# A change to a kernel

A Trainium2 kernel in Tile. Each change is traced through the code before it is run; then its result is given, and at the end why.

## The inputs

From the reference program:

~~~python
D_MODEL = 1024
BATCH = 1
SEQ = 512
DEPTH = 2
N_MIXERS = 2
EXPAND = 2
D_INNER = EXPAND * D_MODEL
M_HEADS = 4
M_HEAD_DIM = D_INNER // M_HEADS
CONV_WIDTH = 4
G_HEADS = 4
G_KEY_DIM = D_INNER // 2
G_KEY_HEAD = G_KEY_DIM // G_HEADS
G_VAL_HEAD = D_INNER // G_HEADS
G_GATE_RANK = 16
G_GATE_TAU = 16.0
G_IN_WIDTH = 2 * G_KEY_DIM + 2 * D_INNER + G_GATE_RANK
CHUNK = 64
NORM_EPS = 1e-6
N_MLSTM_LAYERS = (DEPTH + 1) // 2
N_GLA_LAYERS = DEPTH // 2
kernel_name = 'hybrid_mlstm_gla_sandwich'
_drawn_inputs = setup_inputs
def setup_inputs(seed: int = 0) -> dict:
    key = jax.random.key(seed)
    ks = jax.random.split(key, 24)
    nA, nB, E, D = N_MLSTM_LAYERS, N_GLA_LAYERS, D_INNER, D_MODEL
    def nrm(k, shape, scale=1.0):
        return jax.random.normal(k, shape, jnp.float32) * scale
    f_bias = jnp.linspace(3.0, 6.0, M_HEADS, dtype=jnp.float32)[None, :] + nrm(ks[10], (nA, M_HEADS), 0.1)
    i_bias = nrm(ks[11], (nA, M_HEADS), 0.1)
    return {
        'x': nrm(ks[0], (BATCH, SEQ, D)),
        'pre_norm_w': 1.0 + nrm(ks[1], (DEPTH, D), 0.02),
        'post_norm_w': 1.0 + nrm(ks[2], (DEPTH, D), 0.02),
        'm_w_in': nrm(ks[3], (nA, D, 2 * E), D ** -0.5),
        'm_conv_w': nrm(ks[4], (nA, CONV_WIDTH, E), CONV_WIDTH ** -0.5),
        'm_conv_b': nrm(ks[5], (nA, E), 0.02),
        'm_wq': nrm(ks[6], (nA, M_HEADS, M_HEAD_DIM, M_HEAD_DIM), M_HEAD_DIM ** -0.5),
        'm_wk': nrm(ks[7], (nA, M_HEADS, M_HEAD_DIM, M_HEAD_DIM), M_HEAD_DIM ** -0.5),
        'm_wv': nrm(ks[8], (nA, M_HEADS, M_HEAD_DIM, M_HEAD_DIM), M_HEAD_DIM ** -0.5),
        'm_w_gate': nrm(ks[9], (nA, 3 * E, 2 * M_HEADS), 0.1 * (3 * E) ** -0.5),
        'm_b_gate': jnp.concatenate([i_bias, f_bias], axis=-1),
        'm_norm_w': 1.0 + nrm(ks[12], (nA, E), 0.02),
        'm_skip': 1.0 + nrm(ks[13], (nA, E), 0.02),
        'm_w_out': nrm(ks[14], (nA, E, D), E ** -0.5),
        'g_w_in': nrm(ks[15], (nB, D, G_IN_WIDTH), D ** -0.5),
        'g_w_gate_up': nrm(ks[16], (nB, G_GATE_RANK, G_KEY_DIM), G_GATE_RANK ** -0.5),
        'g_b_gate': nrm(ks[17], (nB, G_KEY_DIM), 0.1),
        'g_norm_w': 1.0 + nrm(ks[18], (nB, E), 0.02),
        'g_w_out': nrm(ks[19], (nB, E, D), E ** -0.5),
    }
def setup_inputs(seed=0):
    import zlib
    import numpy as np
    out = dict(_drawn_inputs(seed))
    spreads = {}
    factors = {}
    for name, (base, spread) in spreads.items():
        noise = np.random.default_rng([zlib.crc32(name.encode()), seed]).standard_normal(out[name].shape)
        drawn = base * np.exp(spread * noise) if base else spread * noise
        out[name] = __import__('jax').numpy.asarray(drawn.astype(out[name].dtype))
    for name, factor in factors.items():
        out[name] = (out[name] * factor).astype(out[name].dtype)
    return out
~~~

## The kernel

This version passes the check below. Parts that the changes do not touch are left out, as marked.

~~~python
from contextlib import ExitStack
import numpy as np
import concourse.bass as bass
import concourse.tile as tile
from concourse import mybir
from concourse._compat import with_exitstack
F32 = mybir.dt.float32
F32R = mybir.dt.float32r
I32 = mybir.dt.int32
AF = mybir.ActivationFunctionType
ALU = mybir.AluOpType
AX = mybir.AxisListType
P = 128
T = 512
D = 1024
E = 2048
KD = D // P
KE = E // P
NH = 4
HT = 4
EPS = 1e-6
NEG = -1.0e30
OFF = [0, 512, 896, 1152]
WID = [512, 384, 256, 128]
SW = 1280
PV_PRE = 0
PV_POST = 16
PV_CW = 32
PV_CB = 96
PV_MNW = 112
PV_SKIP = 128
PV_GB = 144
PV_GNW = 152
PV_BI = 168
PV_BF = 169
NPV = 170
MAX_HALF = 32.0
NT2 = 63
LA = 2
def exact_scores(nc, A, G, qraw, kraw, sq, masks, tmps, pss, mm, lvl_masks):
    for i in range(2):
        nc.sync.dma_start(masks[i], lvl_masks[i])
    e, sc = tmps
    for h in range(NH):
        nc.vector.memset(A[h], 0.0)
        for lv, half in enumerate([256, 128, 64, 32, 16, 8, 4, 2, 1, 0]):
            for i in range(2):
# ... lines 48 to 53 left out
                nc.vector.tensor_sub(e.rearrange("p (b t) -> p b t", t=2 * half), gb,
                                     gb[:, :, half - 1:half].broadcast_to(list(gb.shape)))
                nc.scalar.activation(e, e, AF.Abs)
                nc.scalar.activation(e, e, AF.Exp, scale=-1.0 / 16)
                nc.vector.tensor_mul(sq[i], q, e)
                nc.vector.tensor_mul(sq[2 + i], k, e)
            if half >= P:
                for sb in range(4):
# ... lines 62 to 64 left out
                    t0 = s0 - s0 % (2 * half) + half
                    ps = pss[sb % 2]
                    for i in range(2):
                        mm(ps[:, 0:half], sq[2 + i][:, s0:s0 + P], sq[i][:, t0:t0 + half], i == 0, i == 1)
# ... lines 69 to 71 left out
            m = masks[(lv - 2) // 4][:, (lv - 2) % 4 * P:((lv - 2) % 4 + 1) * P]
            for sb in range(4):
                ps = pss[sb % 2]
                sl = slice(sb * P, (sb + 1) * P)
                for i in range(2):
                    mm(ps[:, 0:P], sq[2 + i][:, sl], sq[i][:, sl], i == 0, i == 1)
                nc.scalar.mul(sc[:, sl], ps[:, 0:P], 1.0 / 16)
                nc.vector.copy_predicated(A[h][:, OFF[sb]:OFF[sb] + P], m, sc[:, sl])
@with_exitstack
def tile_mlstm_gla(ctx, tc, xT, pvec, cst, wg, wvT, w_min, w_qk, w_v, w_mout,
                   w_gqk, w_gr, w_gu, w_gv, w_gz, w_gout, lvl_masks, outT):
    nc = tc.nc
    cp = ctx.enter_context(tc.tile_pool(name="cp", bufs=1))
    wp = ctx.enter_context(tc.tile_pool(name="wp", bufs=3))
    tp = ctx.enter_context(tc.tile_pool(name="tp", bufs=1))
    dp = ctx.enter_context(tc.tile_pool(name="dp", bufs=1, space=bass.MemoryType.DRAM))
    pp = ctx.enter_context(tc.tile_pool(name="pp", bufs=1, space=bass.MemoryType.PSUM))
    ctx.enter_context(tc.manual_schedule(engines={mybir.EngineType.PE, mybir.EngineType.Activation,
                                                  mybir.EngineType.DVE}))
    def t2(name, dt=F32):
        return tp.tile([P, T], dt, tag="t2", bufs=NT2, name=name)
    def t2s(name, n, dt=F32):
        return [t2(f"{name}{i}", dt) for i in range(n)]
    def t5(name, dt=F32):
        return tp.tile([P, SW], dt, tag="t5", bufs=7, name=name)
    def psum(name):
        return pp.tile([P, T], F32, tag="ps", bufs=8, name=name)
    def mm(out, lhsT, rhs, start, stop):
        nc.tensor.matmul(out, lhsT=lhsT, rhs=rhs, start=start, stop=stop)
    HALF = [slice(0, T // 2), slice(T // 2, T)]
    FULL = slice(0, T)
    table = [None]
    def use(name):
        if table[0] != name:
            nc.scalar.preload_act_table_set(name)
            table[0] = name
    LNEXP, SILU = "natural_log_exp_and_others", "silu_and_others"
    def split(hi, lo, src):
        nc.scalar.copy(hi, src)
        nc.vector.tensor_sub(lo, src, hi.bitcast(F32))
    jobs, laters, steps = [], [], []
    def job(fn, *srcs, n=1):
        jobs.append((fn, srcs, n))
    def later(k, fn):
        laters.append([k, fn])
    def load_raw(src):
        raw = wp.tile([P, 1024], F32, tag="raw", name="raw")
        nc.sync.dma_start(raw, src)
        return raw
    def split_chunk(raw, kind):
        if kind == "ring":
            hi = wp.tile([P, 1024], F32R, tag="whi", name="whi")
            lo = wp.tile([P, 1024], F32R, tag="wlo", name="wlo")
        elif kind == "keep":
            hi, lo = t5("khi", F32R)[:, 0:1024], t5("klo", F32R)[:, 0:1024]
        else:
            hi, lo = t2s("khi", 2, F32R), t2s("klo", 2, F32R)
            for i in range(2):
                split(hi[i], lo[i], raw[:, i * T:(i + 1) * T])
            return hi, lo
        split(hi, lo, raw)
        return [hi[:, 0:T], hi[:, T:]], [lo[:, 0:T], lo[:, T:]]
    def part(w, off, n):
        return w[off // T][:, off % T:off % T + n]
    def run_jobs():
        srcs = [x for _, ss, _ in jobs for x in ss]
        raws, ready, used = [], [], 0
        for fn, ss, n in jobs:
            used += len(ss)
            while len(ready) < min(used + LA, len(srcs)):
                while len(raws) < min(len(ready) + 3, len(srcs)):
                    raws.append(load_raw(srcs[len(raws)][0]))
                i = len(ready)
                ready.append(split_chunk(raws[i], srcs[i][1]))
            due = [x for x in laters if x[0] <= 1]
            for x in laters:
# ... lines 148 to 151 left out
            for _ in range(n):
                if steps:
                    steps.pop(0)()
            fn(*ready[used - len(ss):used])
        assert not steps and not laters
        jobs.clear()
    ring = lambda ap: (ap, "ring")
    keep = lambda ap: (ap, "keep")
    use(SILU)
    xt = t2s("x", KD)
    pv = cp.tile([P, NPV], F32, name="pv")
    nc.sync.dma_start(xt[0], xT[0:P])
    nc.sync.dma_start(pv, pvec)
    def col(i, rows=P):
        return pv[0:rows, i:i + 1]
    raw0 = []
    for k in range(1, KD):
        nc.sync.dma_start(xt[k], xT[k * P:(k + 1) * P])
        if k in (1, 5):
            raw0.append(load_raw(w_min[len(raw0)]))
    cs = cp.tile([P, 4 * P + 20], F32, name="cs")
    nc.scalar.dma_start(cs, cst)
    ident = cs[:, 0:P]
    ones_f = cs[:, P:2 * P]
    selg = cs[:, 3 * P:4 * P]
    csr = cp.tile([P, 3 * P + 20], F32R, name="csr")
    ident_r = csr[:, 0:P]
    ones_r = csr[:, P:2 * P]
    mneg_r = csr[:, 2 * P:3 * P]
    sel_r = csr[:, 3 * P:3 * P + 20]
    epst = cp.tile([P, 1], F32, name="epst")
    nc.vector.memset(epst, EPS)
    tiny = cp.tile([P, 1], F32, name="tiny")
    nc.vector.memset(tiny, 1e-37)
    def rstd_of(acc, n, sl=FULL):
        ps = psum("ssq")[:, sl]
        mm(ps, ones_f, acc[:, sl], True, True)
        rs = t2("rs")
        use(LNEXP)
        nc.scalar.activation(rs[:, sl], ps, AF.Ln, bias=epst, scale=1.0 / n)
        nc.scalar.activation(rs[:, sl], rs[:, sl], AF.Exp, scale=-0.5)
        return rs
    def add_square(acc, src, sl=FULL):
        sq = t2("sq")
        nc.scalar.square(sq[:, sl], src)
        if acc is None:
            return sq
        nc.vector.tensor_add(acc[:, sl], acc[:, sl], sq[:, sl])
        return acc
    def proj(ps, chunk, rhi, rlo, start=True, stop=True, sl=FULL):
        whi, wlo = chunk
        n = len(rhi)
        for k in range(n):
            wh, wl = part(whi, k * P, P), part(wlo, k * P, P)
            mm(ps, wh, rhi[k][:, sl], start and k == 0, False)
            mm(ps, wh, rlo[k][:, sl], False, False)
            mm(ps, wl, rhi[k][:, sl], False, stop and k == n - 1)
    def natural(pss, chunk, base, lhi, llo, total):
        whi, wlo = chunk
        for kk in range(2):
            k = base + kk
            wh, wl = whi[kk], wlo[kk]
            for st in range(4):
                tb = slice(st * P, (st + 1) * P)
                mm(pss[st], lhi[k][:, tb], wh, k == 0, False)
                mm(pss[st], lhi[k][:, tb], wl, False, False)
                mm(pss[st], llo[k][:, tb], wh, False, k == total - 1)
    ghi, glo = t2s("ghi", KD, F32R), t2s("glo", KD, F32R)
    first = []
    fps = [psum(f"u0{i}") for i in range(2)]
    def first_mm(i, k):
        (whi, wlo), ps = first[i], fps[i]
        wh, wl = part(whi, k * P, P), part(wlo, k * P, P)
        mm(ps, wh, ghi[k], k == 0, False)
        mm(ps, wh, glo[k], False, False)
        mm(ps, wl, ghi[k], False, k == KD - 1)
    accx = None
    for k in range(KD):
        nc.scalar.activation(ghi[k], xt[k], AF.Identity, scale=col(PV_PRE + k))
        nc.vector.scalar_tensor_tensor(glo[k], xt[k], col(PV_PRE + k), ghi[k].bitcast(F32),
                                       op0=ALU.mult, op1=ALU.subtract)
        if k in (1, 5):
            first.append(split_chunk(raw0[len(first)], "ring"))
        if k >= 1:
            for kk in ([0, 1] if k == 1 else [k]):
                first_mm(0, kk)
        if k >= 5:
            for kk in (range(6) if k == 5 else [k]):
                first_mm(1, kk)
    for k in range(KD):
        accx = add_square(accx, xt[k])
    nc.vector.tensor_copy(csr[:, 0:3 * P], cs[:, 0:3 * P])
    nc.vector.tensor_copy(csr[:, 3 * P:], cs[:, 4 * P:])
    wgs = t2("wgs")[:, 0:384].rearrange("p (a b) -> p a b", b=8)
    wgr = t2("wgr", F32R).rearrange("p (a b) -> p a b", b=16)
    wur = t2("wur", F32R)[:, 0:256].rearrange("p (a b) -> p a b", b=16)
    nc.scalar.dma_start(wgs, wg)
    hhi, hlo = t2s("hhi", KD, F32R), t2s("hlo", KD, F32R)
    uc_d = dp.tile([KE, P, T], F32, name="uc_d")
    gacc = psum("gacc")
    gcount = [0]
    def gate_add(w, hi, lo):
        for r in (hi, lo):
            mm(gacc[0:16, :], w, r, gcount[0] == 0, gcount[0] == 95)
            gcount[0] += 1
    A = [None] * NH
    V = [None] * NH
    st = {}
    uh, ul, ch, cl, q, kq = ({} for _ in range(6))
    def u_evac(n, src):
        uh[n], ul[n] = t2("uhi", F32R), t2("ulo", F32R)
        split(uh[n], ul[n], src)
        c = t2("conv")
        nc.scalar.activation(c, src, AF.Identity, bias=col(PV_CB + n), scale=col(PV_CW + 48 + n))
        for j in range(1, 4):
            nc.vector.scalar_tensor_tensor(c[:, j:], src[:, 0:T - j], col(PV_CW + 16 * (3 - j) + n),
                                           c[:, j:], op0=ALU.mult, op1=ALU.add)
        def act():
            uc = t2("uc")
            use(SILU)
            nc.scalar.activation(uc, c, AF.Silu)
            nc.sync.dma_start(uc_d[n], uc)
            ch[n], cl[n] = t2("chi", F32R), t2("clo", F32R)
            split(ch[n], cl[n], uc)
        later(1, act)
    def u_scaled(n, ps):
        u = t2("u32")
        nc.vector.tensor_mul(u, ps, st["rsx"])
        u_evac(n, u)
    def h_step(k):
        hf = t2("hf")
        nc.vector.scalar_tensor_tensor(hf, xt[k], col(PV_PRE + k), st["rsx"], op0=ALU.mult, op1=ALU.mult)
        split(hhi[k], hlo[k], hf)
    def u_job(n):
        def run(chunk):
            ps = psum("u")
            if n < 4:
                proj(ps, chunk, ghi, glo)
                if n == 2:
                    st["rsx"] = rstd_of(accx, D)
                    for i in range(2):
                        u_scaled(i, fps[i])
                u_scaled(n, ps)
                if n == 3:
                    steps.extend([lambda k=k: h_step(k) for k in range(KD)])
            else:
                proj(ps, chunk, hhi, hlo)
                u_evac(n, ps)
        job(run, ring(w_min[n]))
    def load_fold(h):
        st["wvt", h] = t2s("wvt", 4)
        for et in range(4):
            nc.sync.dma_start(st["wvt", h][et], wvT[h, et])
    def fold(h):
        ps = psum("gf")[:, 0:32].rearrange("p (a b) -> p a b", b=8)
        wt = st["wvt", h]
        for kt in range(4):
            for et in range(4):
                mm(ps[:, kt, :], wt[et][:, kt * P:(kt + 1) * P], wgs[:, 32 + 4 * h + et, :], et == 0, et == 3)
        o = wur[:, 4 * h:4 * h + 4, :]
        nc.scalar.copy(o[:, :, 0:8], ps)
        nc.vector.tensor_sub(o[:, :, 8:16], ps, o[:, :, 0:8].bitcast(F32))
        if h == 0:
            nc.scalar.copy(wgr[:, :, 0:8], wgs[:, 0:32, :])
            nc.vector.tensor_sub(wgr[:, :, 8:16], wgs[:, 0:32, :], wgr[:, :, 0:8].bitcast(F32))
    def v_evac(h, pss):
        V[h] = t2s(f"V{h}", 4)
        for i in range(4):
            vs = tp.tile([P, 1], F32, tag="vs", bufs=4, name="vs")
            vr = t2("vr")
            nc.scalar.activation(vr, pss[i], AF.Copy, accum_out=vs)
            vm = tp.tile([P, 1], F32, tag="vm", bufs=4, name="vm")
            nc.vector.tensor_scalar_mul(vm, vs, -1.0 / T)
            nc.vector.tensor_scalar_add(V[h][i], vr, vm)
    def v_job(h, c):
        def run(chunk):
            if c == 0:
                st["v"] = [psum("v") for _ in range(4)]
            pss = st["v"]
            natural(pss, chunk, 2 * c, [uh[4 * h + i] for i in range(4)], [ul[4 * h + i] for i in range(4)], 4)
            if c == 1:
                for i in range(4):
                    gate_add(wur[:, 4 * h + i, :], uh[4 * h + i], ul[4 * h + i])
                later(2 if h else 1, lambda: v_evac(h, pss))
        job(run, ring(w_v[2 * h + c]))
    def qk_job(h, which, c):
        d = (q, kq)[which]
        def run(chunk):
            whi, wlo = chunk
            for e in range(2):
                n = 4 * h + 2 * c + e
                ps = psum("qk")
                for k in range(4):
                    wh, wl = part(whi, k * 256 + e * P, P), part(wlo, k * 256 + e * P, P)
                    mm(ps, wh, ch[4 * h + k], k == 0, False)
                    mm(ps, wh, cl[4 * h + k], False, False)
                    mm(ps, wl, ch[4 * h + k], False, k == 3)
                d[n] = t2("qkh", F32R), t2("qkl", F32R)
                split(*d[n], ps)
            def gates():
                for e in range(2):
                    n = 4 * h + 2 * c + e
                    gate_add(wgr[:, 16 * which + n, :], *d[n])
            later(2, gates)
        job(run, ring(w_qk[which, 2 * h + c]))
    def score(h):
        A[h] = t5(f"A{h}")
        for sb in range(4):
            ps = psum("sc")
            ts = slice(sb * P, T)
            sl = slice(sb * P, (sb + 1) * P)
            o = ps[:, 0:WID[sb]]
            for i in range(4):
                n = 4 * h + i
                mm(o, kq[n][0][:, sl], q[n][0][:, ts], i == 0, False)
                mm(o, kq[n][0][:, sl], q[n][1][:, ts], False, False)
                mm(o, kq[n][1][:, sl], q[n][0][:, ts], False, i == 3)
            nc.scalar.mul(A[h][:, OFF[sb]:OFF[sb] + WID[sb]], o, float(T) ** -0.5)
    zs = [None] * KE
    znext = [0]
    raw_z = []
    def z_job(n=1):
        i = znext[0]
        znext[0] += 1
        def run(chunk):
            ps = psum("z")
            proj(ps, chunk, hhi, hlo)
            def evac():
                zs[i] = t2(f"z{i}")
                nc.scalar.copy(zs[i], ps)
                raw_z.append(i)
            later(1, evac)
        job(run, ring(w_min[16 + i]), n=n)
    def silu_z():
        use(SILU)
        for i in raw_z:
            nc.scalar.activation(zs[i], zs[i], AF.Silu)
        raw_z.clear()
    load_fold(0)
    for h in range(NH):
        if h:
            job(lambda h=h: load_fold(h), n=0)
        for i in range(4):
            if 4 * h + i >= 2:
                u_job(4 * h + i)
        job(lambda h=h: fold(h))
        for c in range(2):
            v_job(h, c)
        if h:
            job(lambda h=h: score(h - 1))
        for which in range(2):
            for c in range(2):
                qk_job(h, which, c)
    R16 = 16
    br = tp.tile([P, T], F32R, tag="br", name="br")
    ac = cp.tile([P, 4 * R16], F32, name="ac")
    g = {}
    def rows(name):
        g[name] = t2(name)[0:R16, :]
        return g[name]
    def gates1():
        nc.vector.memset(br.bitcast(F32), 0.0)
        nc.vector.memset(rows("zr"), 0.0)
        nc.scalar.copy(rows("gs"), gacc[0:16, :])
    def gates2():
        ips, fps = psum("ips"), psum("fps")
        mm(fps[0:R16, :], selg[0:16, 16:32], g["gs"], True, True)
        mm(ips[0:R16, :], selg[0:16, 0:16], g["gs"], True, True)
        gi, ab, lf = rows("gi"), rows("ab"), rows("lf")
        nc.scalar.activation(ab, fps[0:R16, :], AF.Abs, bias=col(PV_BF, R16))
        nc.vector.tensor_scalar(lf, fps[0:R16, :], scalar1=col(PV_BF, R16), scalar2=0.0,
                                op0=ALU.add, op1=ALU.min)
        use(LNEXP)
        nc.scalar.activation(ab, ab, AF.Exp, scale=-1.0)
        nc.scalar.activation(ab, ab, AF.Ln, bias=1.0)
        nc.scalar.activation(gi, ips[0:R16, :], AF.Identity, bias=col(PV_BI, R16))
        nc.vector.tensor_sub(lf, lf, ab)
        mrow, fm, gl, ar, bb = (rows(n) for n in ("mrow", "fm", "gl", "ar", "bb"))
        nc.vector.tensor_tensor(fm.rearrange("p (b t) -> p b t", t=P), lf.rearrange("p (b t) -> p b t", t=P),
                                selg[0:R16, 32:36].unsqueeze(2).broadcast_to([R16, 4, P]), op=ALU.mult)
        nc.vector.tensor_tensor_scan(gl, fm, g["zr"], 0.0, op0=ALU.add, op1=ALU.add)
        nc.vector.tensor_sub(ar, gi, gl)
        nc.vector.tensor_tensor_scan(mrow, lf, gi, 0.0, op0=ALU.add, op1=ALU.max)
        nc.vector.tensor_sub(bb, gl, mrow)
        nc.vector.tensor_scalar_max(mrow, mrow, -51.0)
    def gates3():
        nc.scalar.copy(br[0:16, :], g["bb"])
        nc.scalar.copy(br[64:80, :], g["mrow"])
        nc.vector.tensor_sub(br[32:48, :], g["bb"], br[0:16, :].bitcast(F32))
        nc.vector.tensor_sub(br[96:112, :], g["mrow"], br[64:80, :].bitcast(F32))
        aps = psum("aps")
        for sb in range(4):
            nc.tensor.transpose(aps[:, sb * R16:(sb + 1) * R16], g["ar"][:, sb * P:(sb + 1) * P],
                                ident[0:R16, 0:R16])
        nc.vector.tensor_copy(ac, aps[:, 0:4 * R16])
    yhi, ylo = [None] * KE, [None] * KE
    S, VS, EM = {}, {}, {}
    def split_scores(h):
        S[h] = t5("shi", F32R), t5("slo", F32R)
        split(*S[h], A[h])
    W = {}
    def decay(h):
        use(LNEXP)
        W[h] = t5("w")
        for sb in range(4):
            ps = psum("dm")
            j = 4 * h + sb
            n = WID[sb]
            mm(ps[:, 0:n], sel_r[0:112, j:j + 1].broadcast_to([112, P]), br[0:112, sb * P:T], True, False)
            mm(ps[:, 0:P], ident_r, mneg_r, False, True)
            nc.scalar.activation(W[h][:, OFF[sb]:OFF[sb] + n], ps[:, 0:n], AF.Exp,
                                 bias=ac[:, sb * R16 + j:sb * R16 + j + 1])
        mps = psum("mps")
        mm(mps, sel_r[0:112, 16 + h:17 + h].broadcast_to([112, P]), br[0:112, :], True, True)
        EM[h] = t2("em")
        nc.scalar.activation(EM[h], mps, AF.Exp, scale=-1.0)
    def weigh(h):
        nc.vector.tensor_mul(A[h], A[h], W[h])
    def split_v(h):
        VS[h] = t2s("vhi", 4, F32R), t2s("vlo", 4, F32R)
        for i in range(4):
            split(VS[h][0][i], VS[h][1][i], V[h][i])
    def attend(ps, h, vt):
        vs = slice(vt * P, (vt + 1) * P)
        (shi, slo), (vhi, vlo) = S[h], VS[h]
        for sb in range(4):
            o = ps[:, sb * P:T]
            sl = slice(OFF[sb], OFF[sb] + WID[sb])
            mm(o, vhi[sb][:, vs], shi[:, sl], sb == 0, False)
            mm(o, vhi[sb][:, vs], slo[:, sl], False, False)
            mm(o, vlo[sb][:, vs], shi[:, sl], False, sb == 3)
    HC, ACC, E2 = {}, {}, {}
    def m_num(h):
        den = psum("den")
        shi, slo = S[h]
        for sb in range(4):
            sl = slice(OFF[sb], OFF[sb] + WID[sb])
            mm(den[:, sb * P:T], ones_r, shi[:, sl], sb == 0, False)
            mm(den[:, sb * P:T], ones_r, slo[:, sl], False, sb == 3)
        ad = t2("ad")
        nc.scalar.activation(ad, den, AF.Abs)
        nc.vector.tensor_max(ad, ad, EM[h])
        E2[h] = t2("e2")
        nc.scalar.activation(E2[h], ad, AF.Square, scale=EPS ** 0.5)
        HC[h] = t2s("hc", 4)
        sqs = []
        for vt in range(4):
            n = 4 * h + vt
            ps = psum("num")
            attend(ps, h, vt)
            sqs.append(t2("sq"))
            nc.scalar.square(sqs[vt], ps)
            nc.vector.scalar_tensor_tensor(HC[h][vt], ps, col(PV_MNW + n), zs[n], op0=ALU.mult, op1=ALU.mult)
# ... lines 505 to 507 left out
    def load_uc(n):
        st["uc", n] = t2("ucr")
        nc.sync.dma_start(st["uc", n], uc_d[n])
    def m_skip(h, vt):
        n = 4 * h + vt
        if vt < 2:
            load_uc(n + 2)
        nc.vector.scalar_tensor_tensor(zs[n], st["uc", n], col(PV_SKIP + n), zs[n], op0=ALU.mult, op1=ALU.mult)
    def m_rstd(h):
        ps = psum("ssq")
        mm(ps, ones_f, ACC[h], True, True)
        rs = t2("rs")
        use(LNEXP)
        nc.vector.scalar_tensor_tensor(rs, ps, 1.0 / T, E2[h], op0=ALU.mult, op1=ALU.add)
        nc.scalar.activation(rs, rs, AF.Ln, bias=tiny)
        nc.scalar.activation(rs, rs, AF.Exp, scale=-0.5)
        st["rs", h] = rs
    def g_rstd(h):
        st["rs", h] = rstd_of(ACC[h], T)
    def m_y(h, vts):
        for vt in vts:
            nc.vector.tensor_mul(HC[h][vt], HC[h][vt], st["rs", h])
        for vt in vts:
            nc.vector.tensor_add(HC[h][vt], HC[h][vt], zs[4 * h + vt])
    def y_split(h, vts):
        for vt in vts:
            n = 4 * h + vt
            yhi[n], ylo[n] = t2(f"yhi{n}", F32R), t2(f"ylo{n}", F32R)
            split(yhi[n], ylo[n], HC[h][vt])
    z_job()
    job(lambda: (score(NH - 1), gates1()))
    job(gates2)
    z_job()
    z_job()
    job(gates3)
    z_job()
    job(lambda: (decay(0), weigh(0), split_scores(0), split_v(0)))
    z_job()
    job(lambda: (decay(1), weigh(1), split_scores(1), load_uc(0), load_uc(1)))
    z_job()
    z_job()
    def head_steps(h):
        m_rstd(h)
        if h + 2 < NH:
            decay(h + 2)
            steps.extend([lambda: (weigh(h + 2), split_scores(h + 2)), lambda: None])
        if h + 1 < NH:
            split_v(h + 1)
        m_y(h, (0, 1))
        steps.extend([lambda: (m_y(h, (2, 3)), y_split(h, (0, 1))), lambda: y_split(h, (2, 3))])
    for h in range(NH - 1):
        job(silu_z, n=0)
        job(lambda h=h: (m_num(h), [m_skip(h, vt) for vt in range(4)]))
        z_job()
        job(lambda h=h: head_steps(h))
        z_job()
        z_job()
        job(lambda h=h: [load_uc(4 * h + 4 + i) for i in range(2)], n=0)
    job(silu_z, n=0)
    job(lambda: (m_num(NH - 1), [m_skip(NH - 1, vt) for vt in range(4)]))
    OUT = {}
    NF = 3
    def out_full(src, n):
        def run(chunk):
            for half in range(2):
                OUT["ps", n, half] = psum("op")[:, HALF[half]]
                proj(OUT["ps", n, half], chunk, yhi[0:8], ylo[0:8], True, False, HALF[half])
        job(run, ring(src[2 * n]))
    def out_job(src, n, c, half, after=None):
        sl = HALF[half]
        def run(chunk):
            r = slice(8 * c, 8 * c + 8)
            if c == 0:
                OUT["ps", n, half] = psum("op")[:, sl]
            ps = OUT["ps", n, half]
            assert c == 0 or all(yhi[r])
            proj(ps, chunk, yhi[r], ylo[r], c == 0, c == 1, sl)
            if c == 1:
                if n == 0 and half == 0:
                    OUT["o"] = t2s("o", KD)
                nc.scalar.copy(OUT["o"][n][:, sl], ps)
                OUT["acc", half] = add_square(OUT["acc", half] if n else None, ps, sl)
            if after:
                after()
        job(run, ring(src[2 * n + c]))
    def residual(layer, half, src, done):
        sl = HALF[half]
        xr = {}
        def load(k):
            if k < KD:
                xr[k] = t2("xr")[:, sl]
                nc.sync.dma_start(xr[k], src(k)[:, sl])
        def rstd():
            OUT["rs", half] = rstd_of(OUT["acc", half], D, sl)
            load(0)
            load(1)
        def add(k):
            o = OUT["o"][k][:, sl]
            nc.vector.scalar_tensor_tensor(o, o, col(PV_POST + 8 * layer + k), OUT["rs", half][:, sl],
                                           op0=ALU.mult, op1=ALU.mult)
            if k:
                done(k - 1, OUT["o"][k - 1][:, sl], sl)
            nc.vector.tensor_add(o, o, xr[k])
            load(k + 2)
            if k == KD - 1:
                done(k, o, sl)
        return rstd, add
    def out_stage(src, early, after_half):
        out_full(src, 0)
        job(early)
        for n in range(1, NF):
            out_full(src, n)
        for half in range(2):
            for n in range(KD):
                if n >= NF:
                    out_job(src, n, 0, half)
                out_job(src, n, 1, half, after_half if (n, half) == (0, 1) else None)
    x1_d = dp.tile([KD, P, T], F32, name="x1_d")
# ... lines 626 to 628 left out
    def x1_done(k, x1, sl):
        if ghi2[k] is None:
            ghi2[k], glo2[k] = t2(f"g2h{k}", F32R), t2(f"g2l{k}", F32R)
        nc.scalar.activation(ghi2[k][:, sl], x1, AF.Identity, scale=col(PV_PRE + 8 + k))
        nc.vector.scalar_tensor_tensor(glo2[k][:, sl], x1, col(PV_PRE + 8 + k),
                                       ghi2[k][:, sl].bitcast(F32), op0=ALU.mult, op1=ALU.subtract)
        acc2[sl.start] = add_square(acc2.get(sl.start), x1, sl)
        nc.sync.dma_start(x1_d[k][:, sl], x1)
    def after_half0():
        rstd, add = residual(0, 0, x_rows, x1_done)
        steps.append(rstd)
        steps.extend([lambda k=k: add(k) for k in range(KD)])
# ... lines 641 to 661 left out
    rst = tp.tile([96, T], F32R, tag="br", name="rst")
    rs1 = cp.tile([P, T], F32, name="rs1")
    rcol = cp.tile([P, 4], F32, name="rcol")
    def low_rank(half):
        sl = HALF[half]
        ps = psum("rps")[0:96, sl]
        for k in range(KD):
            lw = wrst[k // 4][:, k % 4].rearrange("p a b c -> p (a b c)")
            mm(ps, lw, ghi2[k][:, sl], k == 0, False)
            mm(ps, lw, glo2[k][:, sl], False, k == KD - 1)
        st["rps", half] = ps
    def low_rank_evac(half):
        sl = HALF[half]
        r = t2("r")[0:96, sl]
        nc.vector.tensor_mul(r, st["rps", half], rs1[0:96, sl])
        nc.scalar.copy(rst[:, sl], r)
        nc.vector.tensor_sub(rst[32:64, sl], r[32:64], rst[32:64, sl].bitcast(F32))
    def pre_rstd(half):
        sl = HALF[half]
        ps = psum("ssq")[:, sl]
        mm(ps, ones_f, acc2[sl.start][:, sl], True, True)
        use(LNEXP)
        nc.scalar.activation(rs1[:, sl], ps, AF.Ln, bias=epst, scale=1.0 / D)
        nc.scalar.activation(rs1[:, sl], rs1[:, sl], AF.Exp, scale=-0.5)
    def rstd_columns():
        ps = psum("rc")
        for i in range(4):
            nc.tensor.transpose(ps[:, i * P:(i + 1) * P], rs1[:, i * P:(i + 1) * P], ident)
        nc.vector.tensor_copy(rcol, ps.rearrange("p (a b) -> p a b", b=P)[:, :, 0])
    G = [None] * 8
    nref = cp.tile([P, 8], F32, name="nref")
    psc, nsc, pbi, nbi = (cp.tile([P, 8], F32, name=f"gx{i}") for i in range(4))
    def gate_up(j):
        ps = psum("gu")
        mm(ps, guw[j // 4][0:96, j % 4 * P:(j % 4 + 1) * P], rst, True, True)
        ax, mn = t2("ax"), t2("mn")
        nc.scalar.activation(ax, ps, AF.Abs, bias=col(PV_GB + j))
        nc.vector.tensor_scalar(mn, ps, scalar1=col(PV_GB + j), scalar2=0.0, op0=ALU.add, op1=ALU.min)
        use(LNEXP)
        nc.scalar.activation(ax, ax, AF.Exp, scale=-1.0)
        nc.scalar.activation(ax, ax, AF.Ln, bias=1.0)
# ... lines 703 to 714 left out
    sqk = [None] * 2
    def gqk(which, j, chunk, sl=FULL):
        raw = (qraw, kraw)[which]
        if raw[j] is None:
            raw[j] = t2("qkraw")
        ps = psum("gqk")[:, sl]
        proj(ps, chunk, ghi2, glo2, True, True, sl)
        return lambda: nc.vector.tensor_mul(raw[j][:, sl], ps, rs1[:, sl])
    def gscale(which, j):
        e = t2("e")
        use(LNEXP)
        if which == 0:
            nc.scalar.activation(e, G[j], AF.Exp, scale=psc[:, j:j + 1], bias=pbi[:, j:j + 1])
        else:
            nc.scalar.activation(e, G[j], AF.Exp, scale=nsc[:, j:j + 1], bias=nbi[:, j:j + 1])
        if j < 4 and sqk[j // 2] is None:
            sqk[j // 2] = t2s(f"sqk{j // 2}", 4)
        nc.vector.tensor_mul(sqk[j // 2 % 2][2 * which + j % 2], (qraw, kraw)[which][j], e)
    def gscore(h):
        sq = sqk[h % 2]
        A[h] = t5(f"GA{h}")
        for sb in range(4):
            ps = psum("gsc")
            o = ps[:, 0:WID[sb]]
            for i in range(2):
                mm(o, sq[2 + i][:, sb * P:(sb + 1) * P], sq[i][:, sb * P:T], i == 0, i == 1)
            nc.scalar.mul(A[h][:, OFF[sb]:OFF[sb] + WID[sb]], o, 1.0 / 16)
            d = A[h][:, OFF[sb]:OFF[sb] + P]
            nc.gpsimd.affine_select(d, d, pattern=[[1, P]], compare_op=ALU.is_ge, fill=0.0, base=0,
                                    channel_multiplier=-1)
    kept = {}
    def kept_a(w, j, kind):
        def run(chunk):
            kept[w, j] = chunk
            later(1, gqk(w, j, chunk, HALF[0]))
        job(run, (w_gqk[w, j], kind), n=2)
    def kept_b(w, j):
        job(lambda: later(2, gqk(w, j, kept[w, j], HALF[1])))
# ... lines 753 to 773 left out
    def full_qk(w, j, after):
        def run(chunk):
            ev = gqk(w, j, chunk)
            later(1, lambda: (ev(), after and after()))
        job(run, ring(w_gqk[w, j]))
# ... lines 779 to 792 left out
    def gv_job(h, c):
        def run(chunk):
            if c == 0:
                st["gv", h] = [psum("gv") for _ in range(4)]
            pss = st["gv", h]
            natural(pss, chunk, 2 * c, ghi2, glo2, 8)
            if c == 3:
                def evac():
                    VS[h] = t2s("gvhi", 4, F32R), t2s("gvlo", 4, F32R)
                    for i in range(4):
                        hi, lo = VS[h][0][i], VS[h][1][i]
                        nc.scalar.activation(hi, pss[i], AF.Identity, scale=rcol[:, i:i + 1])
                        nc.vector.scalar_tensor_tensor(lo, pss[i], rcol[:, i:i + 1], hi.bitcast(F32),
                                                       op0=ALU.mult, op1=ALU.subtract)
                later(1, evac)
        job(run, ring(w_gv[h, c]))
    mx = cp.tile([P, 1], F32, name="mx")
    mx1 = cp.tile([1, 1], F32, name="mx1")
    wide = cp.tile([1, 1], I32, name="wide")
    def range_test():
        mxp = psum("mxp")
        nc.tensor.transpose(mxp[0:1, 0:P], mx, ident)
        nc.vector.reduce_max(mx1, mxp[0:1, 0:P], axis=AX.X)
        nc.vector.tensor_scalar(wide, mx1, scalar1=MAX_HALF, scalar2=None, op0=ALU.is_gt)
    def branch():
        pss = [psum("lv") for _ in range(2)]
        for ps in pss:
            nc.vector.memset(ps[:, 0:1], 0.0)
        flag = nc.values_load(wide[0:1, 0:1], min_val=0, max_val=1)
        with tc.If(flag):
            exact_scores(nc, A, G, qraw, kraw, sqk[0], [t.bitcast(I32) for t in sqk[1][0:2]], sqk[1][2:4],
                         pss, mm, lvl_masks)
        table[0] = None
    def g_att(h):
        pt = t2s("pt", 4)
        acc = None
        for vt in range(4):
            n = 4 * h + vt
            ps = psum("o")
            attend(ps, h, vt)
            nc.vector.scalar_tensor_tensor(pt[vt], ps, col(PV_GNW + n), zs[n], op0=ALU.mult, op1=ALU.mult)
            acc = add_square(acc, ps)
        HC[h], ACC[h] = pt, acc
    def g_y(h, vt):
        n = 4 * h + vt
        y = HC[h][vt]
        nc.vector.tensor_mul(y, y, st["rs", h])
        if vt:
            y_split(h, [vt - 1])
        if vt == 3:
            y_split(h, [3])
    def gz_job(n):
        def run(chunk):
            ps = psum("gz")
            proj(ps, chunk, ghi2, glo2)
            zs[n] = t2(f"gz{n}")
            nc.vector.tensor_mul(zs[n], ps, rs1)
            def act():
                use(SILU)
                nc.scalar.activation(zs[n], zs[n], AF.Silu)
            later(1, act)
        job(run, ring(w_gz[n]))
# ... lines 855 to 869 left out
        job(lambda h=h: g_att(h))
# ... lines 871 to 876 left out
    def early1():
        g_rstd(NH - 1)
        steps.extend([lambda v=v: (g_y(NH - 1, v), g_y(NH - 1, v + 1)) for v in (0, 2)])
    def x_done(k, x, sl):
        nc.sync.dma_start(outT[k * P:(k + 1) * P, sl], x)
    x1_rows = lambda k: x1_d[k]
    def after_half1():
        rstd, add = residual(1, 0, x1_rows, x_done)
        steps.append(rstd)
        steps.extend([lambda k=k: add(k) for k in range(KD)])
# ... lines 887 to 890 left out
def _host(inputs):
    a = {k: np.ascontiguousarray(np.asarray(v)) for k, v in inputs.items()}
    cc = np.ascontiguousarray
    out = {}
    out["xT"] = cc(a["x"].reshape(T, D).T)
    pm = lambda v: v.reshape(-1, P).T
    c1 = lambda v: np.concatenate([np.repeat(v, 4), np.zeros(P - 16, np.float32)])[:, None]
    bg = a["m_b_gate"].reshape(8)
    out["pvec"] = cc(np.concatenate([
        pm(a["pre_norm_w"]), pm(a["post_norm_w"]), pm(a["m_conv_w"]), pm(a["m_conv_b"]),
        pm(a["m_norm_w"]), pm(a["m_skip"]), pm(a["g_b_gate"]), pm(a["g_norm_w"]),
        c1(bg[:4]), c1(bg[4:])], axis=1))
    cst = np.zeros((P, 4 * P + 20), np.float32)
    cst[:, 0:P] = np.eye(P)
    cst[:, P:2 * P] = 1.0
    s, t = np.meshgrid(np.arange(P), np.arange(P), indexing="ij")
    cst[:, 2 * P:3 * P] = np.where(t < s, NEG, 0.0)
    for h in range(4):
        for sb in range(4):
            j = 4 * h + sb
            for base in (0, 8):
                cst[base + h, 3 * P + j] = 1.0
                cst[base + 4 + h, 3 * P + 16 + j] = 1.0
            cst[j, 3 * P + 32:3 * P + 36] = (np.arange(4) >= sb)
            cst[j, 4 * P + j] = 1.0
            cst[32 + j, 4 * P + j] = 1.0
        cst[64 + 4 * h, 4 * P + 16 + h] = 1.0
        cst[96 + 4 * h, 4 * P + 16 + h] = 1.0
    out["cst"] = cst
    out["wg"] = cc(a["m_w_gate"].reshape(48, P, 8).transpose(1, 0, 2))
    wv = a["m_wv"].reshape(4, 512, 512)
    out["wvT"] = cc(wv.transpose(0, 2, 1).reshape(4, 4, P, 512))
    colc = lambda w, kt, n: cc(w.reshape(kt, P, w.shape[1] // n, n).transpose(2, 1, 0, 3).reshape(-1, P, kt * n))
    rowc = lambda w: cc(w.reshape(w.shape[0] // 256, 2, P, w.shape[1]).transpose(0, 2, 1, 3).reshape(-1, P, 1024))
    out["w_min"] = colc(a["m_w_in"].reshape(D, 2 * E), 8, P)
    out["w_qk"] = np.stack([np.concatenate([colc(a[n].reshape(4, 512, 512)[h], 4, 256) for h in range(4)])
                            for n in ("m_wq", "m_wk")])
    out["w_v"] = np.concatenate([rowc(wv[h]) for h in range(4)])
    outc = lambda w: cc(w.reshape(2, 8, P, 8, P).transpose(3, 0, 2, 1, 4).reshape(16, P, 1024))
    out["w_mout"] = outc(a["m_w_out"].reshape(E, D))
    gw = a["g_w_in"].reshape(D, 6160)
    out["w_gqk"] = np.stack([colc(gw[:, 0:1024], 8, P), colc(gw[:, 1024:2048], 8, P)])
    out["w_gr"] = cc(gw[:, 6144:].reshape(8, P, 16).transpose(1, 0, 2))
    out["w_gu"] = cc(a["g_w_gate_up"].reshape(16, 1024))
    out["w_gv"] = np.stack([rowc(cc(gw[:, 2048 + 512 * h:2048 + 512 * (h + 1)])) for h in range(4)])
    out["w_gz"] = colc(gw[:, 4096:6144], 8, P)
    out["w_gout"] = outc(a["g_w_out"].reshape(E, D))
    lm = np.zeros((8, P, P), np.int32)
    for i, half in enumerate([64, 32, 16, 8, 4, 2, 1]):
        lm[i] = (s // (2 * half) == t // (2 * half)) & (s % (2 * half) < half) & (t % (2 * half) >= half)
    lm[7] = s == t
    out["lvl_masks"] = lm.reshape(2, 4, P, P).transpose(0, 2, 1, 3).reshape(2, P, 4 * P)
    return {k: cc(v) for k, v in out.items()}
_INS = ["xT", "pvec", "cst", "wg", "wvT", "w_min", "w_qk", "w_v", "w_mout",
        "w_gqk", "w_gr", "w_gu", "w_gv", "w_gz", "w_gout", "lvl_masks"]
def kernel(**inputs):
    import concourse.bacc as bacc
    from concourse.bass_utils import run_bass_kernel_spmd
    host = _host(inputs)
    nc = bacc.Bacc("TRN2", target_bir_lowering=False, num_devices=1)
    arrays, args = {}, []
    for name in _INS:
        arr = host[name]
        arrays[f"in_{name}"] = arr
        args.append(nc.dram_tensor(f"in_{name}", arr.shape, mybir.dt.from_np(arr.dtype), kind="ExternalInput").ap())
    args.append(nc.dram_tensor("out_dram", (D, T), F32, kind="ExternalOutput").ap())
    with tile.TileContext(nc) as tc:
        tile_mlstm_gla(tc, *args)
    r = run_bass_kernel_spmd(nc, [arrays], core_ids=[0])
    return np.ascontiguousarray(r.results[0]["out_dram"].T).reshape(1, T, D)
~~~

## The check

Each version is built for the chip and then run in the instruction-level simulator with its race detector on. The run must end, and the outputs must be finite and agree with the reference within bounds. A version can fail by a data race, a semaphore race, a deadlock, NaN or inf, wrong values, a read of memory that it has not written, or a refusal by the build. The simulator fills memory that was never written with NaN and refuses most reads of bytes that still belong to an earlier tile. Tile gives a tile its slot at its first write; tiles of one tag take their slots in the order in which the code first writes them, while other ready work may be reordered; a deadlock over slots is found when the kernel is built.

## Change 1, to the kernel above

~~~diff
--- before.py
+++ after.py
@@ -78,7 +78,7 @@
                 nc.scalar.mul(sc[:, sl], ps[:, 0:P], 1.0 / 16)
                 nc.vector.copy_predicated(A[h][:, OFF[sb]:OFF[sb] + P], m, sc[:, sl])
 @with_exitstack
-def tile_mlstm_gla(ctx, tc, xT, pvec, cst, wg, wvT, w_min, w_qk, w_v, w_mout,
+def tile_mlstm_gla(ctx, tc, xT, pvec, cst, wg, wgv, w_min, w_qk, w_v, w_mout,
                    w_gqk, w_gr, w_gu, w_gv, w_gz, w_gout, lvl_masks, outT):
     nc = tc.nc
     cp = ctx.enter_context(tc.tile_pool(name="cp", bufs=1))
@@ -160,15 +160,16 @@
     use(SILU)
     xt = t2s("x", KD)
     pv = cp.tile([P, NPV], F32, name="pv")
-    nc.sync.dma_start(xt[0], xT[0:P])
-    nc.sync.dma_start(pv, pvec)
+    nc.scalar.dma_start(pv, pvec)
     def col(i, rows=P):
         return pv[0:rows, i:i + 1]
-    raw0 = []
-    for k in range(1, KD):
+    raw0 = [wp.tile([P, 1024], F32, tag="raw", name="raw") for _ in range(2)]
+    for k in range(KD):
         nc.sync.dma_start(xt[k], xT[k * P:(k + 1) * P])
-        if k in (1, 5):
-            raw0.append(load_raw(w_min[len(raw0)]))
+        if k in (0, 2):
+            nc.sync.dma_start(raw0[0][:, k * 256:k * 256 + T], w_min[0][:, k * 256:k * 256 + T])
+        if k == 4:
+            nc.sync.dma_start(raw0[1], w_min[1])
     cs = cp.tile([P, 4 * P + 20], F32, name="cs")
     nc.scalar.dma_start(cs, cst)
     ident = cs[:, 0:P]
@@ -183,6 +184,11 @@
     nc.vector.memset(epst, EPS)
     tiny = cp.tile([P, 1], F32, name="tiny")
     nc.vector.memset(tiny, 1e-37)
+    warm = t2("warm", F32R)
+    nc.vector.memset(warm.bitcast(F32), 0.0)
+    wps = psum("warm")
+    for _ in range(12):
+        mm(wps, warm[:, 0:P], warm, True, True)
     def rstd_of(acc, n, sl=FULL):
         ps = psum("ssq")[:, sl]
         mm(ps, ones_f, acc[:, sl], True, True)
@@ -225,16 +231,21 @@
         mm(ps, wh, ghi[k], k == 0, False)
         mm(ps, wh, glo[k], False, False)
         mm(ps, wl, ghi[k], False, k == KD - 1)
+    def split_half(raw, hl, i):
+        sl = slice(i * T, (i + 1) * T)
+        split(hl[0][:, sl], hl[1][:, sl], raw[:, sl])
+    wfirst = [[wp.tile([P, 1024], F32R, tag=t, name=t) for t in ("whi", "wlo")] for _ in range(2)]
+    first = [[[w[:, 0:T], w[:, T:]] for w in hl] for hl in wfirst]
     accx = None
     for k in range(KD):
         nc.scalar.activation(ghi[k], xt[k], AF.Identity, scale=col(PV_PRE + k))
         nc.vector.scalar_tensor_tensor(glo[k], xt[k], col(PV_PRE + k), ghi[k].bitcast(F32),
                                        op0=ALU.mult, op1=ALU.subtract)
-        if k in (1, 5):
-            first.append(split_chunk(raw0[len(first)], "ring"))
-        if k >= 1:
-            for kk in ([0, 1] if k == 1 else [k]):
-                first_mm(0, kk)
+        if k in (0, 3):
+            split_half(raw0[0], wfirst[0], k // 3)
+        if k == 5:
+            split(*wfirst[1], raw0[1])
+        first_mm(0, k)
         if k >= 5:
             for kk in (range(6) if k == 5 else [k]):
                 first_mm(1, kk)
@@ -242,9 +253,8 @@
         accx = add_square(accx, xt[k])
     nc.vector.tensor_copy(csr[:, 0:3 * P], cs[:, 0:3 * P])
     nc.vector.tensor_copy(csr[:, 3 * P:], cs[:, 4 * P:])
-    wgs = t2("wgs")[:, 0:384].rearrange("p (a b) -> p a b", b=8)
+    wgs = t2("wgs")[:, 0:256].rearrange("p (a b) -> p a b", b=8)
     wgr = t2("wgr", F32R).rearrange("p (a b) -> p a b", b=16)
-    wur = t2("wur", F32R)[:, 0:256].rearrange("p (a b) -> p a b", b=16)
     nc.scalar.dma_start(wgs, wg)
     hhi, hlo = t2s("hhi", KD, F32R), t2s("hlo", KD, F32R)
     uc_d = dp.tile([KE, P, T], F32, name="uc_d")
@@ -252,15 +262,38 @@
     gcount = [0]
     def gate_add(w, hi, lo):
         for r in (hi, lo):
-            mm(gacc[0:16, :], w, r, gcount[0] == 0, gcount[0] == 95)
+            mm(gacc[0:16, :], w, r, gcount[0] == 0, False)
             gcount[0] += 1
+    vg = cp.tile([P, NH, 4, 8], F32, name="vg")
+    vmean = cp.tile([P, 4 * NH], F32, name="vmean")
+    junk = t2("junk")
+    def v_gate(h, g):
+        w = tp.tile([P, T], F32, tag="t2", bufs=NT2, name="wv")
+        nc.sync.dma_start(w, wgv[h, g:g + 1, :].broadcast_to([P, T]))
+        return w
+    def v_gate_sum(h, g):
+        for i in range(4):
+            nc.vector.scalar_tensor_tensor(junk, V[h][i], 1.0, st["wv", h, g], op0=ALU.mult, op1=ALU.mult,
+                                           accum_out=vg[:, h, i, g:g + 1])
+        if g + 4 < 8:
+            st["wv", h, g + 4] = v_gate(h, g + 4)
+    def v_gates(h):
+        for g in range(4):
+            st["wv", h, g] = v_gate(h, g)
+        steps.extend([lambda g=g: v_gate_sum(h, g) for g in range(8)])
+    def v_gates_end():
+        for h in range(1, NH):
+            nc.vector.tensor_add(vg[:, 0], vg[:, 0], vg[:, h])
+        for i in range(4):
+            mm(gacc[0:8, i * P:(i + 1) * P], vg[:, 0, i, :], ident, False, i == 3)
     A = [None] * NH
     V = [None] * NH
     st = {}
     uh, ul, ch, cl, q, kq = ({} for _ in range(6))
-    def u_evac(n, src):
+    def u_split(n, src):
         uh[n], ul[n] = t2("uhi", F32R), t2("ulo", F32R)
         split(uh[n], ul[n], src)
+    def u_conv(n, src):
         c = t2("conv")
         nc.scalar.activation(c, src, AF.Identity, bias=col(PV_CB + n), scale=col(PV_CW + 48 + n))
         for j in range(1, 4):
@@ -274,10 +307,13 @@
             ch[n], cl[n] = t2("chi", F32R), t2("clo", F32R)
             split(ch[n], cl[n], uc)
         later(1, act)
-    def u_scaled(n, ps):
-        u = t2("u32")
-        nc.vector.tensor_mul(u, ps, st["rsx"])
-        u_evac(n, u)
+    def u_scaled(ns, pss):
+        us = t2s("u32", len(ns))
+        for u, ps in zip(us, pss):
+            nc.vector.tensor_mul(u, ps, st["rsx"])
+        for n, u in zip(ns, us):
+            u_split(n, u)
+        steps.extend([lambda n=n, u=u: u_conv(n, u) for n, u in zip(ns, us)])
     def h_step(k):
         hf = t2("hf")
         nc.vector.scalar_tensor_tensor(hf, xt[k], col(PV_PRE + k), st["rsx"], op0=ALU.mult, op1=ALU.mult)
@@ -289,40 +325,22 @@
                 proj(ps, chunk, ghi, glo)
                 if n == 2:
                     st["rsx"] = rstd_of(accx, D)
-                    for i in range(2):
-                        u_scaled(i, fps[i])
-                u_scaled(n, ps)
-                if n == 3:
+                    u_scaled([0, 1, 2], fps + [ps])
+                else:
+                    u_scaled([3], [ps])
                     steps.extend([lambda k=k: h_step(k) for k in range(KD)])
             else:
                 proj(ps, chunk, hhi, hlo)
-                u_evac(n, ps)
+                u_split(n, ps)
+                u_conv(n, ps)
         job(run, ring(w_min[n]))
-    def load_fold(h):
-        st["wvt", h] = t2s("wvt", 4)
-        for et in range(4):
-            nc.sync.dma_start(st["wvt", h][et], wvT[h, et])
-    def fold(h):
-        ps = psum("gf")[:, 0:32].rearrange("p (a b) -> p a b", b=8)
-        wt = st["wvt", h]
-        for kt in range(4):
-            for et in range(4):
-                mm(ps[:, kt, :], wt[et][:, kt * P:(kt + 1) * P], wgs[:, 32 + 4 * h + et, :], et == 0, et == 3)
-        o = wur[:, 4 * h:4 * h + 4, :]
-        nc.scalar.copy(o[:, :, 0:8], ps)
-        nc.vector.tensor_sub(o[:, :, 8:16], ps, o[:, :, 0:8].bitcast(F32))
-        if h == 0:
-            nc.scalar.copy(wgr[:, :, 0:8], wgs[:, 0:32, :])
-            nc.vector.tensor_sub(wgr[:, :, 8:16], wgs[:, 0:32, :], wgr[:, :, 0:8].bitcast(F32))
     def v_evac(h, pss):
         V[h] = t2s(f"V{h}", 4)
         for i in range(4):
-            vs = tp.tile([P, 1], F32, tag="vs", bufs=4, name="vs")
-            vr = t2("vr")
-            nc.scalar.activation(vr, pss[i], AF.Copy, accum_out=vs)
-            vm = tp.tile([P, 1], F32, tag="vm", bufs=4, name="vm")
-            nc.vector.tensor_scalar_mul(vm, vs, -1.0 / T)
-            nc.vector.tensor_scalar_add(V[h][i], vr, vm)
+            nc.scalar.activation(V[h][i], pss[i], AF.Copy, accum_out=vmean[:, 4 * h + i:4 * h + i + 1])
+        c = vmean[:, 4 * h:4 * h + 4]
+        nc.vector.tensor_scalar_mul(c, c, -1.0 / T)
+        v_gates(h)
     def v_job(h, c):
         def run(chunk):
             if c == 0:
@@ -330,10 +348,8 @@
             pss = st["v"]
             natural(pss, chunk, 2 * c, [uh[4 * h + i] for i in range(4)], [ul[4 * h + i] for i in range(4)], 4)
             if c == 1:
-                for i in range(4):
-                    gate_add(wur[:, 4 * h + i, :], uh[4 * h + i], ul[4 * h + i])
                 later(2 if h else 1, lambda: v_evac(h, pss))
-        job(run, ring(w_v[2 * h + c]))
+        job(run, ring(w_v[2 * h + c]), n=1 if h else 3)
     def qk_job(h, which, c):
         d = (q, kq)[which]
         def run(chunk):
@@ -353,7 +369,7 @@
                     n = 4 * h + 2 * c + e
                     gate_add(wgr[:, 16 * which + n, :], *d[n])
             later(2, gates)
-        job(run, ring(w_qk[which, 2 * h + c]))
+        job(run, ring(w_qk[which, 2 * h + c]), n=1 if h else 2)
     def score(h):
         A[h] = t5(f"A{h}")
         for sb in range(4):
@@ -387,18 +403,16 @@
         for i in raw_z:
             nc.scalar.activation(zs[i], zs[i], AF.Silu)
         raw_z.clear()
-    load_fold(0)
+    nc.scalar.copy(wgr[:, :, 0:8], wgs)
+    nc.vector.tensor_sub(wgr[:, :, 8:16], wgs, wgr[:, :, 0:8].bitcast(F32))
     for h in range(NH):
-        if h:
-            job(lambda h=h: load_fold(h), n=0)
         for i in range(4):
             if 4 * h + i >= 2:
                 u_job(4 * h + i)
-        job(lambda h=h: fold(h))
         for c in range(2):
             v_job(h, c)
         if h:
-            job(lambda h=h: score(h - 1))
+            job(lambda h=h: score(h - 1), n=2)
         for which in range(2):
             for c in range(2):
                 qk_job(h, which, c)
@@ -410,6 +424,7 @@
         g[name] = t2(name)[0:R16, :]
         return g[name]
     def gates1():
+        v_gates_end()
         nc.vector.memset(br.bitcast(F32), 0.0)
         nc.vector.memset(rows("zr"), 0.0)
         nc.scalar.copy(rows("gs"), gacc[0:16, :])
@@ -470,7 +485,10 @@
     def split_v(h):
         VS[h] = t2s("vhi", 4, F32R), t2s("vlo", 4, F32R)
         for i in range(4):
-            split(VS[h][0][i], VS[h][1][i], V[h][i])
+            hi, lo = VS[h][0][i], VS[h][1][i]
+            vm = vmean[:, 4 * h + i:4 * h + i + 1]
+            nc.scalar.activation(hi, V[h][i], AF.Identity, bias=vm)
+            nc.vector.scalar_tensor_tensor(lo, V[h][i], vm, hi.bitcast(F32), op0=ALU.add, op1=ALU.subtract)
     def attend(ps, h, vt):
         vs = slice(vt * P, (vt + 1) * P)
         (shi, slo), (vhi, vlo) = S[h], VS[h]
@@ -534,8 +552,8 @@
             n = 4 * h + vt
             yhi[n], ylo[n] = t2(f"yhi{n}", F32R), t2(f"ylo{n}", F32R)
             split(yhi[n], ylo[n], HC[h][vt])
-    z_job()
-    job(lambda: (score(NH - 1), gates1()))
+    z_job(2)
+    job(lambda: (score(NH - 1), gates1()), n=8)
     job(gates2)
     z_job()
     z_job()
@@ -917,9 +935,10 @@
         cst[64 + 4 * h, 4 * P + 16 + h] = 1.0
         cst[96 + 4 * h, 4 * P + 16 + h] = 1.0
     out["cst"] = cst
-    out["wg"] = cc(a["m_w_gate"].reshape(48, P, 8).transpose(1, 0, 2))
+    mg = a["m_w_gate"].reshape(48, P, 8)
+    out["wg"] = cc(mg[:32].transpose(1, 0, 2))
+    out["wgv"] = cc(a["m_w_gate"].reshape(3, 4, 512, 8)[2].transpose(0, 2, 1))
     wv = a["m_wv"].reshape(4, 512, 512)
-    out["wvT"] = cc(wv.transpose(0, 2, 1).reshape(4, 4, P, 512))
     colc = lambda w, kt, n: cc(w.reshape(kt, P, w.shape[1] // n, n).transpose(2, 1, 0, 3).reshape(-1, P, kt * n))
     rowc = lambda w: cc(w.reshape(w.shape[0] // 256, 2, P, w.shape[1]).transpose(0, 2, 1, 3).reshape(-1, P, 1024))
     out["w_min"] = colc(a["m_w_in"].reshape(D, 2 * E), 8, P)
@@ -941,7 +960,7 @@
     lm[7] = s == t
     out["lvl_masks"] = lm.reshape(2, 4, P, P).transpose(0, 2, 1, 3).reshape(2, P, 4 * P)
     return {k: cc(v) for k, v in out.items()}
-_INS = ["xT", "pvec", "cst", "wg", "wvT", "w_min", "w_qk", "w_v", "w_mout",
+_INS = ["xT", "pvec", "cst", "wg", "wgv", "w_min", "w_qk", "w_v", "w_mout",
         "w_gqk", "w_gr", "w_gu", "w_gv", "w_gz", "w_gout", "lvl_masks"]
 def kernel(**inputs):
     import concourse.bacc as bacc
~~~

### Trace

1. The hunks in order.
- `wvT` becomes `wgv`.
- `pv` loads on the scalar queue. `raw0` is two "raw" tiles, the first filled in two DMAs.
- `warm` (t2) and `wps` (ps) feed 12 matmuls.
- `wfirst` holds ring tiles, split by halves.
- `wgs` shrinks to 256 columns and `wur` goes.
- `gate_add` never stops. `vg`, `vmean`, `junk`, the wv tiles and `v_gates_end` are new.
- `u_evac` splits into `u_split` and `u_conv`; convs 0 to 3 become steps.
- `fold` and `load_fold` go. `v_evac` keeps raw V.
- Step counts `n` change.
- `split_v` subtracts the mean. The host arrays change.

2. Head loads. k=0 writes `raw0[0]` columns 0:512, and k=2 writes 512:1024 (2*256). k=4 loads `raw0[1]`. `split_half` runs at k=0 with i=0 and at k=3 with i=1. `first_mm(0, k)` for k=0..3 reads offsets 0..511 in half 0, and k=4..7 reads half 1, split at k=3. `first_mm(1, ...)` begins at k=5, right after `split(*wfirst[1], raw0[1])`. First writes within whi, wlo and raw follow tile order, with two of three slots used. `pv` is read by the k=0 activation after its DMA, a dependency that Tile tracks. Every byte has a writer.

3. Warm-up. The memset goes through `warm.bitcast(F32)`, the form `br` uses, and covers all 512 columns. The matmuls put 512 fp32 in one bank, each with start and stop true. Nobody reads `wps`, and its slot frees after the twelfth matmul. No NaN comes from zeros.

4. Do the deferred steps finish before their readers? Lines 148 to 151 are left out. The printed `due` test shows that later(1) items are due in the next job, and later(2) one job after.
- u2 adds conv0, conv1, conv2. u3 pops conv0, then appends conv3 and h0..h7.
- v0c0 (n=3) pops conv1..3. v0c1 runs their acts and pops h0..h2.
- qk0 runs `v_evac(0)`, adding 8 sums behind h3..h7, and pops h3, h4. All of `ch[0..3]` exist.
- qk1 pops h5, h6; qk2 pops h7 and s0; qk3 pops s1, s2.
- u4, the first reader of `hhi`, follows h7. u4..u7 pop s3..s6 and v1c0 pops s7.

5. Middle and last heads. For h=1, `v_evac` is due at the second job after v1c1, which is qk0 (score comes between). qk0..qk3 pop 4 and u8..u11 pop 4, leaving 0. h=2 behaves alike. For h=3, qk0..qk3 pop 4, `z_job(2)` pops 2, and the score job with n=8 pops the last 2 before `gates1`. So all 128 `vg` columns are written when `v_gates_end` reads them. The gates of the last qk job are due in that same job, before fn. The suspicion of an unwritten `vg` closes.

6. Gate mathematics. `V[h][i]` is [128 times, 512 features], raw, from `natural`. `wgv[h, g]` is the 512 weights of gate g in the third E block, broadcast to 128 rows. Each sum is therefore the v contribution at time i*128+p. The old fold also used unsubtracted v. `mm(gacc[0:8, i*P:...], vg[:, 0, i, :], ident, False, i == 3)` has lhsT [128,8] and rhs [128,128], giving [8,128]. The first `gate_add` starts over the whole bank and later ones write all 512 columns, so the written bits are set and these add. Rows 0:8 are the hi rows, which `selg` sums with 8:16. Only the last quarter gets a stop; the skill's PSUM page says last_mm has no observable effect on hardware.

7. Mean. `accum_out` writes one `vmean` column per tile; DVE multiplies four by -1/512. `split_v` forms V+vm into hi, then (V+vm)-hi. The subtraction is kept, and `split_v(0)` runs after `gates3`. `accum_out` on `scalar_tensor_tensor` is taken as a sum of the products; the Trainium skill does not say which operation accumulates for this form, so that stays a small residue.

8. Are 63 t2 slots still enough? The tight place is act15 before v3's matmuls. Live: hhi/hlo 16, V0..V2 12, q/kq of head 2 16, `wgr` 1, `junk` 1, making 46. Add uh/ul 8, ch/cl of 12..14 6, and uc15, ch15, cl15 3: 63. The last wv was freed by s7 at u15. The old code had wgr and wur (wgs freed by the PE fold), also 46, so the constant agrees. Here PE can also free uh/ul without waiting for ACT, since `gate_add(wur...)` is gone.

9. Other slot peaks. At u15, act14 with one wv: 46+6+4+3+1=60. At qk3 of h=3: hhi/hlo 16, V 16, wgr and junk 2, ch/cl 8, q/kq 16, wv 4: 62. A replacement wv is requested only after four reads of the old one, so DVE never waits on itself. Early, at u2: xt 8, ghi/glo 16, rs and wgr 2, u32 3, uh/ul 6: 35. PSUM holds gacc, four v banks and three others; the score evacuations are printed ahead of their successors. No cycle appears.

10. SBUF. Before padding, t2 129024, t5 35840, wp 36864, `br` 2048, `rs1` 2048, `cs` 2128, `csr` 1616, `pv` 680, `ac` 256 and small tiles about 200: 210704. The new `vg` 512 and `vmean` 64 give 211280, less the removed vs/vm. The limit is about 212,800. Tiles in left-out lines cannot be summed.

11. Host and builder. `wg` is [128,32,8], matching `wgs` of 256 columns; `wgr` is 512/16=32 groups, copied before jobs run. `_INS` and the signature order agree. The new DVE operands are all SBUF from partition 0. `junk` is rewritten only by DVE and never read. The wv DMA has a stride-0 source, which the DMA page permits, and a destination naming each element once.

12. Weighing. No fault was followed to an end. The riskiest access is `v_gates_end` reading `vg`, closed by `n=8` on the score job; next is the exact fit of 63 slots. The forecast is a pass.

Verdict before the run: it passes the check (chance of passing: 83 in 100).

### Result

The version passed the check.

## Why change 1 passed

A near version read memory that it had not written, or went out of bounds:

~~~text
RuntimeError: Attempt to read data for sbuf tensor vg_255 (id: 68) accessed memory that's partially uninitialized
~~~

From that version to this one:

~~~diff
--- before.py
+++ after.py
@@ -370,5 +370,5 @@
                     gate_add(wgr[:, 16 * which + n, :], *d[n])
             later(2, gates)
-        job(run, ring(w_qk[which, 2 * h + c]))
+        job(run, ring(w_qk[which, 2 * h + c]), n=1 if h else 2)
     def score(h):
         A[h] = t5(f"A{h}")
@@ -413,5 +413,5 @@
             v_job(h, c)
         if h:
-            job(lambda h=h: score(h - 1))
+            job(lambda h=h: score(h - 1), n=2)
         for which in range(2):
             for c in range(2):
@@ -553,6 +553,6 @@
             yhi[n], ylo[n] = t2(f"yhi{n}", F32R), t2(f"ylo{n}", F32R)
             split(yhi[n], ylo[n], HC[h][vt])
-    z_job()
-    job(lambda: (score(NH - 1), gates1()))
+    z_job(2)
+    job(lambda: (score(NH - 1), gates1()), n=8)
     job(gates2)
     z_job()
~~~

The rule comes from the code and the simulator's check of written memory: every `vg` column must be written before `v_gates_end` reads it. The eight `v_gate_sum` steps of each head are deferred into `steps` and run only as jobs pop them, while `gates1` calls `v_gates_end()` at once.

Head 3 is tightest. Its `v_evac` is due at its first qk job and queues eight sums on an empty list. The four qk jobs pop four, `z_job(2)` pops two, and `job(lambda: (score(NH - 1), gates1()), n=8)` pops the remaining two before its function runs. All 128 columns are then written.

In the near version, the sums of heads 0 to 2 also drain by the last of head 3's `u_job` calls, that of u15. For head 3, however, the qk jobs pop four, plain `z_job()` one and the score job one. The sums for g = 6 and 7 are still queued, so two of the eight gate columns in each of head 3's four row blocks, 8 of 128, are unwritten. `v_gates_end` adds `vg[:, h]` for h = 3, which likely is the read behind "vg_255 ... partially uninitialized". The later `assert not steps` would not catch this, since further jobs drain the rest. The pops at z and score jobs protect the version that passed.

On a chip. No chip run of this version is shown, and a pass in the simulator leaves that open.

The trace in hindsight. The forecast was right. Step 5 decided it: it counted head 3's pops as 4, 2 and 2 before `gates1`, and step 12 named the `vg` read with `n=8` as the closing line. The pass settles the doubt in step 7, that `accum_out` on `scalar_tensor_tensor` sums the products, for the simulator; it also settles the 63-slot fit of step 8 and the SBUF total of step 10, whose unseen tiles could not be added. Steps 4 and 5 leaned on the left-out lines of `run_jobs` for the countdown of `later(2, ...)`.

To carry over. When work that fills a buffer moves into a queue drained a few steps per job, count the pops between the last enqueue and the first read, above all for the last head, where no jobs of a next head add pops before the read.
